# A change to a kernel

A Trainium2 kernel in raw Bass. Each change is traced through the code before it is run; then its result is given, and at the end why.

## The inputs

From the reference program:

~~~python
D_MODEL = 1024
BATCH = 1
SEQ = 256
DEPTH = 1
GRID_W = 64
HEAD_DIM = 64
NA_HEADS = 8
NA_WIN_H = 8
NA_WIN_W = 16
GQA_HEADS = 8
GQA_KV_HEADS = 2
Q_BLOCK = 128
ROPE_THETA = 10000.0
PEER_HEADS = 8
PEER_NKEYS = 128
PEER_EXPERTS = PEER_NKEYS * PEER_NKEYS
PEER_QDIM = 256
PEER_HALF = PEER_QDIM // 2
PEER_TOPK = 16
PEER_CHUNK = 128
EPS = 1e-6
NA_WIDTH = NA_HEADS * HEAD_DIM
GQA_Q_WIDTH = GQA_HEADS * HEAD_DIM
GQA_KV_WIDTH = GQA_KV_HEADS * HEAD_DIM
IN_SPLITS = (NA_WIDTH, NA_WIDTH, NA_WIDTH, GQA_Q_WIDTH, GQA_KV_WIDTH, GQA_KV_WIDTH, D_MODEL, D_MODEL)
IN_WIDTH = sum(IN_SPLITS)
IN_SPLIT_POINTS = tuple(int(p) for p in np.cumsum(IN_SPLITS)[:-1])
GDN_HEADS = 4
GDN_DK = 128
GDN_DV = 128
HG_HEADS = 4
HG_DK = 128
HG_DV = 128
GDN_QK = GDN_HEADS * GDN_DK
GDN_V = GDN_HEADS * GDN_DV
HG_K = HG_HEADS * HG_DK
HG_V = HG_HEADS * HG_DV
D_MIX = GDN_V + HG_V
D_IN = 2 * GDN_QK + 2 * GDN_V + 2 * GDN_HEADS + 2 * HG_K + 2 * HG_V
CONV_K = 4
CHUNK = 64
N_EXPERTS = 64
def setup_inputs(seed=0):
    out = dict(first_inputs(seed))
    for name, value in second_inputs(seed + 1).items():
        if name != "x":
            out[name + "_2"] = value
    return out
def setup_inputs(seed=0):
    import zlib
    import numpy as np
    out = dict(_drawn_inputs(seed))
    spreads = {}
    factors = {'norm1_w_2': 3.744,
     'gdn_norm_w_2': 34.458,
     'hg_lb_2': 8.0,
     'hg_norm_w_2': 28.356,
     'final_norm_w_2': 8.798,
     'norm2_w_2': 8.0,
     'router_bias_2': 7.302}
    for name, (base, spread) in spreads.items():
        noise = np.random.default_rng([zlib.crc32(name.encode()), seed]).standard_normal(out[name].shape)
        drawn = base * np.exp(spread * noise) if base else spread * noise
        out[name] = jnp.asarray(drawn.astype(out[name].dtype))
    for name, factor in factors.items():
        out[name] = (out[name] * factor).astype(out[name].dtype)
    return out
~~~

## The kernel

This version passes the check below. Parts that the changes do not touch are left out, as marked.

~~~python
from contextlib import ExitStack
import numpy as np
import concourse.bass as bass
from concourse import mybir
F32 = mybir.dt.float32
F32R = mybir.dt.float32r
U32 = mybir.dt.uint32
I32 = mybir.dt.int32
BF16 = mybir.dt.bfloat16
ALU = mybir.AluOpType
ACT = mybir.ActivationFunctionType
AX = mybir.AxisListType.X
P = 128
SLOT = 2048
NS = 4
NEG = -1e30
LOW = -3e38
EPS = 1e-6
PASSES = ((0, 0), (0, 1), (1, 0))
CONSTS = [("ident", 128), ("ones", 128), ("triu", 128), ("level", 7 * 128), ("sel", 4 * 128), ("cos", 128),
          ("sin", 128), ("iota", 128), ("eps", 1), ("one", 1), ("strict", 128), ("tok", 2), ("tok8", 2)]
VECS = [("c", 8), ("conv", 48), ("lb", 8), ("w8", 64), ("alog", 4), ("dt", 4)]
# ... lines 23 to 25 left out
    at, out = 0, {}
# ... lines 27 to 29 left out
    return out, at
CO, CN = offsets(CONSTS)
VO, VN = offsets(VECS)
# ... lines 33 to 45 stand in the diff
    def __init__(self, nc, ctx):
        self.nc, self.ctx, self.made = nc, ctx, {}
    def base(self, name):
# ... lines 49 to 54 left out
class Own:
    def __init__(self, eng, sems, name):
        self.e, self.sems, self.name, self.count, self.at = eng, sems, name, {}, None
    def step(self, inst, signal=None):
        signal = signal or self.name
        self.count[signal] = self.count.get(signal, 0) + 1
        inst.then_inc(self.sems(signal), 1)
        self.at = (signal, self.count[signal])
    def last(self):
        if self.at:
            self.wait_ge(*self.at)
    def wait_ge(self, signal, value):
        self.e.wait_ge(self.sems(signal), self.sems.base(signal) + value)
    def pass_fence(self):
        self.last()
        self.e.sem_inc(self.sems("fence"), 1)
    def fence(self, n, others):
        self.last()
        self.e.sem_inc(self.sems("fence"), 1)
        self.e.wait_ge(self.sems("fence"), n)
class Arena:
    def __init__(self, t, size):
        self.t, self.size, self.at = t, size, 0
# ... lines 78 to 89 left out
def program(nc, I, out):
    ctx = ExitStack()
    with ctx:
# ... lines 93 to 97 left out
        modrow = nc.dram_tensor("modrow", [1, 4096], F32, kind="Internal").ap()
# ... lines 99 to 107 left out
        big = whole.enter_context(nc.sbuf_tensor("big", [P, SIZE], F32))
        with ExitStack() as early:
            HTR0, WR0 = place_pairs(early, 0)
# ... lines 111 to 128 left out
        mem = Arena(big, SIZE)
        ring = mem(NS, SLOT)
        X = mem(2, 1024)
        CST = mem(CN)
        VEC = mem(VN)
        SM = mem(192)
# ... lines 135 to 147 left out
        def bc(a, shape):
            return a.to_broadcast(shape)
        ident, ones, eps, iota = const("ident"), const("ones"), const("eps"), const("iota")
# ... lines 151 to 154 left out
        units, at = [], {}
# ... lines 156 to 158 left out
        LIN = {"w_in": 0, "w_q": 17, "w_in2": 25, "w_out2": 41}
        LO = {"w_in": 0, "w_in2": 17, "w_out2": 33}
        def low_done(name, j):
            return ("query lo", 2 * j + 2) if name == "w_q" else ("lin lo", 2 * (LO[name] + j) + 2)
        def linear_units(name, n):
            for j in range(n):
                unit((name, j), I[name][j], low_done(name, j))
# ... lines 166 to 171 left out
        seq_at = {x: q for q, x in enumerate(seq)}
        def half_done(kind, i):
            q = seq_at[(kind, i)]
            return ("p lo pool", q + 1) if q < POOLED else ("p lo", q + 1 - POOLED)
        def u_unit(m):
            unit(("u", m), I["peer"][2 * m:2 * m + 2, :, 0:1024].rearrange("a p n -> p a n"), half_done("u", 2 * m + 1))
        ada = [(k, j) for j in range(3) for k in range(8)]
        def ada_unit(n):
# ... lines 180 to 192 stand in the diff
        for m in range(64):
            unit(("v", m), I["peer"][2 * m:2 * m + 2, :, 1024:2048].rearrange("a p n -> p a n"), half_done("v", 2 * m + 1))
            if NA // 2 + m < 64:
                u_unit(NA // 2 + m)
        for j in range(16):
            unit(("w_in2", j), I["w_in2"][j], low_done("w_in2", j))
            if 7 <= j < 15:
                ada_unit(16 + j - 7)
# ... lines 201 to 204 left out
        before = len(units)
# ... lines 206 to 226 left out
        def bank(b):
            return ps[:, b, :]
        def half_(t):
            return slice(t * 128, (t + 1) * 128)
        def tiles(b, m=2):
            return ps[:, b, :].rearrange("p (m n) -> p m n", m=m)
# ... lines 233 to 240 left out
        def scaled_V(V, call, t, dst, src, gain, signal=None):
            V.wait_ge("root", 2 * call + t + 1)
# ... lines 243 to 255 left out
        def turn_A(A, call, pairs):
            for t in range(2):
                for q in range(2):
                    A.wait_ge("turned", 4 * call + 2 * t + q + 1)
                    A.step(A.e.activation(pairs[:, 0, 4 * q:4 * q + 4, half_(t)], tiles(2 * t + q, 4), ACT.Copy), "turn hi")
        def turn_whole_A(A, call, whole, pair=None):
            for t in range(2):
                for q in range(2):
                    A.wait_ge("turned", 4 * call + 2 * t + q + 1)
# ... lines 265 to 274 left out
        def split_A(A, WR, name, j):
            u, n = LIN[name] + j, at[(name, j)]
            landed(A, n)
            if name == "w_in2" and j == 1:
                A.wait_ge("p used", len(seq))
            if j >= 2:
                A.wait_ge("lin mm", u - 1)
            for i in range(2):
                A.step(A.e.activation(WR[:, 2 * (u % 2) + i, 0, :], placed(n)[:, i * 1024:(i + 1) * 1024], ACT.Copy),
                       "lin hi")
        def split_V(V, WR, name, j):
            u, n = LIN[name] + j, at[(name, j)]
            landed(V, n)
            for i in range(2):
                V.wait_ge("lin hi", 2 * u + i + 1)
                V.step(V.e.tensor_tensor(WR[:, 2 * (u % 2) + i, 1, :], placed(n)[:, i * 1024:(i + 1) * 1024],
                                         WR[:, 2 * (u % 2) + i, 0, :].bitcast(F32), ALU.subtract), "lin lo")
        def linear_T(T, HTR, WR, name, j, by_token, b):
            u = LIN[name] + j
            T.wait_ge(*low_done(name, j))
            for m in range(2):
                for k in range(8):
                    w = WR[:, 2 * (u % 2) + k // 4, :, :]
                    for i, (x, y) in enumerate(PASSES):
                        if by_token:
                            l, r = HTR[:, x, k, m * 128:(m + 1) * 128], w[:, y, (k % 4) * 256:(k % 4 + 1) * 256]
                        else:
                            o = (k % 4) * 256 + m * 128
                            l, r = w[:, x, o:o + 128], HTR[:, y, k, :]
                        inst = T.e.matmul(bank(b)[:, m * 256:(m + 1) * 256], l, r, start=k == 0 and i == 0,
                                          stop=k == 7 and i == 2)
            T.step(inst, "lin mm")
        mem.at = base0
# ... lines 308 to 310 left out
        mem.at = base0
# ... lines 312 to 314 left out
        QK = mem(2, 10, 64)
        VB = mem(2, 128)
        SG = mem(8, 2, 256)
        BIAS = mem(2, 8, 256)
        RW = mem(128)
# ... lines 320 to 325 stand in the diff
        mem.at = mark2 + 7936
        MOD0 = mem(4096)
        EMPTY = mem(64)
        assert mem.at <= SIZE
        def ada_V(V, n, dst):
            k, u = ada[n][0], at[("w_ada", n)]
            landed(V, u)
            V.last()
            V.step(V.e.scalar_tensor_tensor(out=dst, in0=placed(u), scalar=CA_[:, k:k + 1], in1=dst, op0=ALU.mult,
                                            op1=ALU.add), "mod part")
        def first_G(G):
            G.step(G.e.memset(MOD0, 0.0))
            G.last()
            G.e.dma_start(MOD0[0:1, :], I["b_ada"][:, 0:4096]).then_inc(s("b_ada"), 16)
            G.wait_ge("empty", 1)
            G.e.dma_start(lists.rearrange("(p e) o -> p (e o)", e=64), EMPTY.bitcast(U32)).then_inc(s("emptied"), 16)
        def first_A(A):
# ... lines 343 to 346 left out
            A.step(A.e.activation(SM[:, 180:181], eps, ACT.Sqrt))
            A.wait_ge("x", 16)
            roots_A(A, 0, X, JK0, None)
            split_A(A, WR0, "w_in", 0)
            turn_A(A, 0, HTR0)
            A.fence(3, 3)
        def first_V(V):
# ... lines 354 to 359 left out
            split_V(V, WR0, "w_in", 0)
            turn_V(V, 0, HTR0)
            V.fence(3, 3)
        def first_T(T):
# ... lines 364 to 398 stand in the diff
                    V.step(V.e.tensor_copy(KA[:, 2 * j - 4:2 * j - 2, :], p), "w_in ev v")
                elif 4 <= j < 6:
                    V.step(V.e.tensor_copy(VA[:, :, (j - 4) * 256:(j - 3) * 256], p), "w_in ev v")
# ... lines 402 to 436 stand in the diff
            q5 = QK.rearrange("p t h (a b c) -> p t h a b c", a=2, b=2)
            r5 = R1.rearrange("p t h (a b c) -> p t h a b c", a=2, b=2)
            for b_ in range(2):
# ... lines 440 to 489 stand in the diff
        SB = mem(2, 256)
        EB = mem(4, 256)
        ET = mem(3, 256)
        MG = mem(8, 256)
        TM = mem(2, 512)
        MX = SM[:, 32:64]
# ... lines 496 to 502 stand in the diff
                    lo = 64 * (h % 2)
# ... lines 504 to 519 stand in the diff
                    T.step(inst, "weights turned")
                if i >= 3:
                    j = i - 3
# ... lines 523 to 560 stand in the diff
                    m = MX[:, i:i + 1]
                    V.wait_ge("scores", i + 1)
# ... lines 563 to 580 stand in the diff
                    g = j // 8
                    r = SM[:, 100:108]
                    V.wait_ge("exp", j + 1)
                    V.step(V.e.reciprocal(r, LS[:, j - 7:j + 1]))
                    V.wait_ge("values", j + 1)
                    if g:
                        V.wait_ge("yk turned", g)
                    V.last()
                    V.step(V.e.tensor_tensor(YK.rearrange("p (h d) -> p h d", h=8),
# ... lines 590 to 598 stand in the diff
                    landed(T, at[("w_pa", j)])
                    landed(T, at[("w_pb", j)])
                if c >= 4:
                    T.wait_ge("gated", c - 3)
                for w, name in enumerate(("w_pa", "w_pb")):
                    wv = placed(at[(name, j)]).rearrange("p (k n) -> p k n", k=4)
                    for k in range(4):
                        inst = T.e.matmul(bank(c % 4)[:, w * 256:(w + 1) * 256], wv[:, k, m * 128:(m + 1) * 128],
                                          YT[:, w, k, :], start=k == 0, stop=k == 3)
                T.step(inst, "merge mm")
            T.wait_ge("merged", 8)
            for j in range(4):
# ... lines 611 to 613 left out
                for m in range(2):
                    for k in range(8):
# ... lines 616 to 625 stand in the diff
                V.step(V.e.tensor_tensor(t1, bank(c % 4), SG[:, c, :, :].rearrange("p w n -> p (w n)"), ALU.mult), "gated")
                V.last()
                V.step(V.e.tensor_tensor(MG[:, c, :], t1[:, 0:256], t1[:, 256:512], ALU.add), "merged")
            for j in range(4):
# ... lines 630 to 635 stand in the diff
            for j in range(2):
                split_A(A, WR0, "w_q", j)
            A.fence(9, 3)
        mem.at = base
# ... lines 640 to 643 left out
        mem.at = base0
# ... lines 645 to 654 left out
        mem.at = base0 + (NA - SHIFT) * 256 - 9984
# ... lines 656 to 679 left out
        def raw_of(q):
            kind, i = seq[q]
            return placed(at[(kind, i // 2)])[:, (i % 2) * 1024:(i % 2 + 1) * 1024]
        def best16(V, rows):
# ... lines 684 to 687 left out
            yield 1.0
            for n, (sc, s2, v0, v1, i0, i1) in enumerate(rows):
# ... lines 690 to 692 left out
            yield 1.0
            for sc, s2, v0, v1, i0, i1 in rows:
                V.step(V.e.max_index(out=i0, in_max=v0, in_values=sc))
            yield 1.0
            for n, (sc, s2, v0, v1, i0, i1) in enumerate(rows):
# ... lines 698 to 700 left out
            yield 1.0
            for n, (sc, s2, v0, v1, i0, i1) in enumerate(rows):
                V.wait_ge(seconds[0], seconds[1] - len(rows) + n + 1)
# ... lines 704 to 709 stand in the diff
            for j in range(8):
                if j >= 4:
                    T.wait_ge("qp", j - 3)
                linear_T(T, HTR0, WR0, "w_q", j, False, 2 * j % 8)
                T.wait_ge("qp", j + 1)
                if j >= 4:
                    T.wait_ge("key scores", j - 3)
# ... lines 717 to 720 left out
                                          SK[:, 2 * j + p_, :], start=True, stop=True)
                T.step(inst, "key mm")
# ... lines 723 to 728 stand in the diff
            for j in range(8):
                if 2 <= j + 1 < 8:
                    split_A(A, WR0, "w_q", j + 1)
                elif j + 1 == 8:
                    half_A(A, 0)
                    half_A(A, 1)
                A.wait_ge("lin mm", LIN["w_q"] + j + 1)
                if j >= 2:
                    A.wait_ge("key mm", j - 1)
                A.step(A.e.activation(QP[:, j % 2, :, :], tiles(2 * j % 8), ACT.Copy), "qp")
                A.wait_ge("key mm", j + 1)
                A.step(A.e.activation(SCR[:, :, 2 * j:2 * j + 2, :],
                                      bank((2 * j + 1) % 8).rearrange("p (t a n) -> p t a n", t=2, a=2), ACT.Copy),
                       "key scores")
        def keys_G(G):
            for j in range(8):
                u, n = LIN["w_q"] + j, at[("w_q", j)]
                landed(G, n)
                for i in range(2):
                    G.wait_ge("lin hi", 2 * u + i + 1)
                    G.step(G.e.tensor_tensor(WR0[:, 2 * (u % 2) + i, 1, :], placed(n)[:, i * 1024:(i + 1) * 1024],
# ... lines 750 to 761 left out
        def best_keys_V(V, j):
            V.wait_ge("key scores", j + 1)
            return best16(V, [(SCR[:, t_, hp, :], S20[:, 2 * t_ + hp % 2, 0:128], TV[:, t_, hp, 0:8], TV[:, t_, hp, 8:16],
                               TI[:, t_, hp, 0:8], TI[:, t_, hp, 8:16]) for t_ in range(2) for hp in (2 * j, 2 * j + 1)])
        def best_pairs_V(V, g):
# ... lines 767 to 770 left out
            V.wait_ge("key scores", 8)
# ... lines 772 to 800 left out
        def gates_V(V, g):
# ... lines 802 to 804 left out
            V.wait_ge("best exp", g + 1)
# ... lines 806 to 812 left out
        def quad_V(V, n):
            b = quad_buffer(n)
            V.wait_ge("turned choices", n // 32 + 1)
            if n >= 2:
                V.wait_ge("quad mm", n - 1)
# ... lines 818 to 822 left out
        mem.at = base
# ... lines 824 to 828 left out
        mem.at = SIZE - 2048
        HT2 = mem(8, 256)
        def half_A(A, q):
            landed(A, at[(seq[q][0], seq[q][1] // 2)])
            if q < 4:
                A.wait_ge("lin mm", LIN["w_q"] + (7 if q < 2 else 8))
# ... lines 835 to 844 left out
        def peer_T(T):
            T.wait_ge("key scores", 8)
            for q, (kind, i) in enumerate(seq):
# ... lines 848 to 874 left out
                if kind == "u" and i < NA:
                    for n in QUADS_OF[i]:
                        T.wait_ge("quad", n + 1)
                        if n >= 2:
                            T.wait_ge("quad ev", n - 1)
# ... lines 880 to 885 left out
        def peer_A(A):
            for q, (kind, i) in enumerate(seq):
# ... lines 888 to 895 left out
                if kind == "u":
                    for g in [g for g in EXP_AT if EXP_AT[g] == i]:
                        A.wait_ge("best", g + 1)
                        e = GV_[:, g // 2, 64 * (g % 2):64 * (g % 2) + 64]
                        A.step(A.e.activation(e, e, ACT.Exp), "best exp")
                    if i - SHIFT == early_slot:
                        A.wait_ge("choices", 2)
# ... lines 903 to 906 left out
                    if i in TURN_AT:
                        t_ = TURN_AT.index(i)
                        A.wait_ge("choices", t_ + 1)
# ... lines 910 to 912 left out
                    for n in QUADS_OF[i] if i < NA else ():
                        r = n // 4
                        A.wait_ge("quad mm", n + 1)
# ... lines 916 to 930 left out
        def peer_V(V):
# ... lines 932 to 978 left out
            V.wait_ge("mod back", 16)
# ... lines 980 to 988 left out
        def peer_G(G):
# ... lines 990 to 992 left out
            for r in range(16):
                G.wait_ge("quad ev", 4 * r + 4)
# ... lines 995 to 997 left out
            for m in range(16):
# ... lines 999 to 1003 left out
                if m == 9:
                    G.wait_ge("mod stored", 16)
                    G.wait_ge("hid lo", 60)
                    G.e.dma_start(MOD[:, 0:4096], bc(modrow, [P, 4096])).then_inc(s("mod back"), 16)
# ... lines 1008 to 1029 left out
        mem.at = base
# ... lines 1031 to 1036 left out
        QKV = mem(12, 256)
# ... lines 1038 to 1044 left out
        mem.at = SIZE - 2048
# ... lines 1046 to 1049 left out
        LBV, OML = SM[:, 140:144], SM[:, 144:148]
# ... lines 1051 to 1056 left out
        QN, KN = QKV[:, 0:4, :], QKV[:, 4:8, :]
# ... lines 1058 to 1063 left out
        def w_in2_T(T):
            for j in range(16):
# ... lines 1066 to 1088 left out
                if 6 <= j < 10:
                    for n in (2 * j - 12, 2 * j - 11):
                        T.wait_ge("diagonal", n + 1)
                        if n >= 3:
                            T.wait_ge("spread ev" if n < 7 else "lengths", n - 2 if n < 7 else n - 6)
                        T.step(T.e.matmul(bank(1 + n % 3), ones, DIAG[:, n % 2, :, :].rearrange("p h n -> p (h n)"),
                                          start=True, stop=True), "spread")
            T.wait_ge("mod part", 24)
# ... lines 1097 to 1101 left out
        def w_in2_A(A):
            A.wait_ge("mod 2 zero", 1)
            A.e.dma_start(MOD2[0:1, :], I["b_ada"][:, 4096:6144]).then_inc(s("b_ada 2"), 16)
            A.wait_ge("lb diff", 1)
# ... lines 1106 to 1108 left out
            for j in range(16):
# ... lines 1110 to 1115 left out
                A.wait_ge("lin mm", LIN["w_in2"] + j + 1)
# ... lines 1117 to 1153 left out
                if j == 9:
                    A.wait_ge("lb", 1)
                    A.last()
                    for c in range(4):
                        A.step(A.e.activation(LF[:, c, :], LF[:, c, :], ACT.Ln, scale=OML[:, c:c + 1],
                                              bias=LBV[:, c:c + 1]), "forget")
            for n in range(4):
                A.wait_ge("mod tail", n + 1)
# ... lines 1162 to 1164 left out
        def w_in2_V(V):
            lb = vec("lb")
# ... lines 1167 to 1183 left out
            V.wait_ge("lb exp", 1)
# ... lines 1185 to 1190 left out
            V.step(V.e.tensor_scalar(OML, LBV, -1.0, 1.0, ALU.mult, ALU.add), "lb")
            for j in range(16):
                if 2 <= j + 1 < 16:
                    split_V(V, WR0, "w_in2", j + 1)
                if j < 6:
                    V.wait_ge("w_in2 ev a", j + 1)
# ... lines 1197 to 1243 left out
                if 10 <= j < 12:
                    V.wait_ge("lin mm", LIN["w_in2"] + j + 1)
# ... lines 1246 to 1270 left out
        def forget_T(T):
# ... lines 1272 to 1301 left out
            T.wait_ge("h ss", 1)
# ... lines 1303 to 1311 left out
        def forget_V(V):
# ... lines 1313 to 1318 left out
            for k in range(7):
# ... lines 1320 to 1329 left out
                V.wait_ge("h exp", k + 1)
# ... lines 1331 to 1343 left out
            V.wait_ge("h eb exp", 1)
            V.step(V.e.tensor_tensor(H_EB[:, :, 128:256], H_EB[:, :, 128:256], QB[:, :, 128:256], ALU.mult))
            yield
            V.wait_ge("h eb exp", 2)
# ... lines 1348 to 1370 left out
        def forget_G(G):
            for k in range(7):
                G.wait_ge("h exp", k + 1)
# ... lines 1374 to 1376 left out
        mem.at = mark3
# ... lines 1378 to 1395 left out
        def delta_T(T):
            other = forget_T(T)
            for q in range(3):
                for h in range(4):
                    src = QKV[:, 8 + h, q * 128:(q + 1) * 128] if q < 2 else KN[:, h, 0:128]
# ... lines 1401 to 1403 left out
            for t in range(2):
                for i, rhs in enumerate((KBT, QN)):
                    if t and i:
                        T.wait_ge("vt", 1)
# ... lines 1408 to 1411 left out
            for k in range(7):
                for t in range(2):
                    T.wait_ge("lmk", 2 * k + t + 1)
                    if k:
                        T.wait_ge("xx", 2 * k + t - 1)
                    elif t:
                        T.wait_ge("vt", 2)
# ... lines 1419 to 1423 left out
                for t in range(2):
                    T.wait_ge("xx", 2 * k + t + 1)
                    if k == 0 and t == 0:
                        T.wait_ge("vt", 3)
# ... lines 1428 to 1435 left out
            for t in range(2):
                if t:
                    T.wait_ge("g ss", 1)
# ... lines 1439 to 1447 left out
                T.wait_ge("xx", 14 + t + 1)
# ... lines 1449 to 1463 left out
        def delta_A(A):
            other = forget_A(A)
            A.step(A.e.activation(EG, GROW[:, :, 128:256], ACT.Exp), "g eg")
            for q in range(3):
                A.wait_ge("v turned", q + 1)
# ... lines 1469 to 1471 left out
            A.wait_ge("tl", 1)
# ... lines 1473 to 1492 left out
        def delta_V(V):
# ... lines 1494 to 1499 left out
            V.wait_ge("vt", 2)
# ... lines 1501 to 1505 left out
            V.wait_ge("tl exp", 1)
            V.wait_ge("vt", 3)
            V.step(V.e.tensor_tensor(heads(KTOK), heads(KTOK), bc(TL.unsqueeze(2), [P, 4, 128]), ALU.mult), "g kt")
            for t in range(2):
# ... lines 1510 to 1512 left out
                V.wait_ge("dt exp", t + 1)
# ... lines 1514 to 1538 left out
            for t in range(2):
# ... lines 1540 to 1547 left out
                if t == 0:
                    V.wait_ge("g ss mm", 1)
# ... lines 1550 to 1553 left out
        mem.at = mark3
# ... lines 1555 to 1575 left out
        def back_V(V):
            V.wait_ge("row gdn", 32)
            for t in range(2):
# ... lines 1579 to 1584 left out
                V.wait_ge("o root", 2 * t + 1)
# ... lines 1586 to 1595 left out
                V.wait_ge("o root", 2 * t + 2)
# ... lines 1597 to 1607 left out
            for j in range(4):
# ... lines 1609 to 1611 left out
                V.wait_ge("lin mm", LIN["w_out2"] + j + 1)
# ... lines 1613 to 1624 left out
        mem.size = CUT
        mem.at = base
# ... lines 1627 to 1662 left out
        def router_A(A):
            A.e.dma_start(WRT, I["router"].rearrange("p (k n) -> p k n", k=8)).then_inc(s("router"), 16)
# ... lines 1665 to 1673 left out
            A.e.dma_start(gscratch, GTT[0:64, :]).then_inc(s("gates stored"), 16)
            A.fence(33, 3)
        def router_T(T):
            T.wait_ge("xn", 10)
            turn_T(T, 4, XN4)
            T.wait_ge("router", 16)
# ... lines 1680 to 1705 left out
        def router_V(V):
# ... lines 1707 to 1774 left out
            V.wait_ge("gates turned", 1)
# ... lines 1776 to 1818 left out
        mem.at = mem_ways
# ... lines 1820 to 1942 left out
        def slots_A(A):
# ... lines 1944 to 1951 left out
            for i in range(65):
# ... lines 1953 to 1959 left out
                if i:
                    A.wait_ge("hidden turned", i)
# ... lines 1962 to 1985 left out
        def slots_V(V):
# ... lines 1987 to 1993 left out
            for i in range(65):
                if i < 64:
# ... lines 1996 to 1998 left out
                    if i >= 2:
                        V.wait_ge("hidden turned", i - 1)
# ... lines 2001 to 2052 left out
        mem.at = mem_ways
# ... lines 2054 to 2112 left out
        def dense_G(G):
            G.wait_ge("gates stored", 16)
# ... lines 2115 to 2120 left out
        mem.at = mem_ways
# ... lines 2122 to 2153 left out
                stream(S, dense, before + NS, len(dense))
        @block.tensor
        def _(eng):
# ... lines 2157 to 2163 stand in the diff
            peer_T(T)
            between_T(T)
            w_in2_T(T)
# ... lines 2167 to 2174 left out
                dense_T(Own(eng, s, "tensor dense"))
        @block.vector
        def _(eng):
# ... lines 2178 to 2184 stand in the diff
            peer_V(V)
            between_V(V)
            w_in2_V(V)
# ... lines 2188 to 2195 left out
            final_V(V)
        @block.scalar
        def _(eng):
# ... lines 2199 to 2205 stand in the diff
            peer_A(A)
            between_A(A)
            w_in2_A(A)
# ... lines 2209 to 2268 left out
def layout(x):
# ... lines 2270 to 2290 left out
    bias = np.full((4, 64, 8, 4, 64), NEG, np.float32)
# ... lines 2292 to 2321 left out
    arrays, I = {}, {}
# ... lines 2323 to 2325 left out
        I[name] = nc.dram_tensor(f"in_{name}", a.shape, _mybir.dt.from_np(a.dtype), kind="ExternalInput").ap()
# ... lines 2327 to 2330 left out
~~~

## The check

Each version is built for the chip and then run in the instruction-level simulator with its race detector on. The run must end, and the outputs must be finite and agree with the reference within bounds. A version can fail by a data race, a semaphore race, a deadlock, NaN or inf, wrong values, a read of memory that it has not written, or a refusal by the build. The simulator fills memory that was never written with NaN and refuses most reads of bytes that still belong to an earlier tile.

## Change 1, to the kernel above

~~~diff
--- before.py
+++ after.py
@@ -33,13 +33,13 @@
 RO, RN = offsets(ROWS)
 CONTINUES = {"row rope": ("row n", 16), "row n2": ("row n", 48), "row nf": ("row n", 64), "row gdn": ("row n", 96),
              "row r": ("x", 16), "row fin": ("row n", 128), "subkeys": ("bias", 16),
-             "router": ("bias", 32), "h exp": ("exp", 32), "xx": ("et a", 16), "lb exp": ("best exp", 4),
-             "tl exp": ("best exp", 5), "dt exp": ("best exp", 6), "o root": ("rope root", 1), "vt": ("qp", 8),
+             "router": ("bias", 32), "h exp": ("exp", 32), "xx": ("et a", 24), "lb exp": ("best exp", 4),
+             "tl exp": ("best exp", 5), "dt exp": ("best exp", 6), "o root": ("rope root", 3), "vt": ("qp", 8),
              "shared act": ("c act", 1), "h mm": ("scores", 32), "v turned": ("weights turned", 32),
              "gates turned": ("yk turned", 4), "kk": ("merge mm", 8), "g out": ("out mm", 4), "sums": ("key mm", 8),
              "logits": ("mod mm", 8), "lmk": ("max", 32), "lb": ("yk", 4),
              "x back": ("x kept", 16), "gates block 0": ("spilled 0", 128), "gates block 1": ("spilled 1", 128),
-             "choices": ("rope turned", 2), "turned choices": ("mod", 8), "quad": ("yt", 4), "quad mm": ("values", 32),
+             "choices": ("rope turned", 3), "sig": ("w_in ev a", 10), "turned choices": ("mod", 8), "quad": ("yt", 4), "quad mm": ("values", 32),
              "quad ev": ("key scores", 8), "h qe": ("gated", 8), "updated": ("merged", 8),
              "entered": ("b_ada", 16), "d act": ("sl", 0), "d gated": ("hd", 0), "d down": ("yb", 0)}
 class Sems:
@@ -180,13 +180,15 @@
             unit(("w_ada", n), I["w_ada"][ada[n][0], ada[n][1]], ("mod part", n + 1))
         for j in range(17):
             unit(("w_in", j), I["w_in"][j], low_done("w_in", j))
-            if j:
-                ada_unit(j - 1)
+            for n in (j - 1,) if 1 <= j < 9 else (8, 9) if j == 12 else (j - 3,) if j > 12 else ():
+                ada_unit(n)
         for j in range(2):
             unit(("w_pa", j), I["w_pa"][j], ("merge mm", 4 * j + 4))
             unit(("w_pb", j), I["w_pb"][j], ("merge mm", 4 * j + 4))
         for j in range(4):
             unit(("w_out", j), I["w_out"][j], ("out mm", j + 1))
+            if 1 <= j < 3:
+                ada_unit(13 + j)
         linear_units("w_q", 8)
         for m in range(64):
             u_unit(m) if m < NA // 2 else None
@@ -320,6 +322,7 @@
         QT = mem(4, 256)
         KT = mem(2, 256)
         mark2 = mem.at
+        mem.at = mark2 + 4864
         R1 = mem(2, 10, 64)
         R2 = mem(2, 12, 64)
         CA_ = SM[:, 120:128]
@@ -364,35 +367,30 @@
             T.wait_ge("const", 16)
             turn_T(T, 0, XN0)
             T.fence(3, 3)
-        def w_in_freed(j):
-            return ("w_in ev a", j + 1) if j < 2 else ("w_in ev v", j - 1) if j < 9 else ("w_in ev a", j - 6)
         def w_in_T(T):
-            for j in range(17):
-                if j >= 8:
-                    T.wait_ge(*w_in_freed(j - 8))
-                linear_T(T, HTR0, WR0, "w_in", j, 4 <= j < 9, j % 8)
+            for j in range(9):
+                if j == 8:
+                    T.wait_ge("w_in ev v", 1)
+                linear_T(T, HTR0, WR0, "w_in", j, 4 <= j, 2 if j == 8 else j)
         def w_in_A(A):
             A.e.dma_start(BIAS, I["na_bias"]).then_inc(s("bias"), 16)
             A.e.dma_start(RW[:, 0:64], row("qn")).then_inc(s("row rope"), 16)
             A.e.dma_start(RW[:, 64:128], row("kn")).then_inc(s("row rope"), 16)
             A.wait_ge("vec", 16)
-            for j in range(17):
-                if j + 1 < 17:
-                    split_A(A, WR0, "w_in", j + 1)
+            for j in range(9):
+                split_A(A, WR0, "w_in", j + 1)
                 if j == 0:
                     A.step(A.e.activation(CA_, vec("c"), ACT.Silu), "c act")
                 if j < 2:
                     A.wait_ge("lin mm", j + 1)
                     A.step(A.e.activation(QA[:, 2 * j:2 * j + 2, :], tiles(j % 8), ACT.Copy, scale=0.125), "w_in ev a")
-                elif j >= 9:
-                    A.wait_ge("lin mm", j + 1)
-                    w, c = (j - 9) // 4, (j - 9) % 4
-                    A.step(A.e.activation(SG[:, 2 * c:2 * c + 2, w, :], tiles(j % 8), ACT.Sigmoid), "w_in ev a")
+        def part_V(V, n):
+            m = ada[n][1] * 2048
+            ada_V(V, n, MOD0[:, m:m + 2048])
         def w_in_V(V):
-            for j in range(17):
-                if j + 1 < 17:
-                    split_V(V, WR0, "w_in", j + 1)
-                p = tiles(j % 8)
+            for j in range(9):
+                split_V(V, WR0, "w_in", j + 1)
+                p = tiles(2 if j == 8 else j)
                 if 2 <= j < 9:
                     V.wait_ge("lin mm", j + 1)
                 if 2 <= j < 4:
@@ -402,35 +400,38 @@
                 elif 6 <= j < 8:
                     V.step(V.e.tensor_copy(QK[:, :, 4 * j - 24:4 * j - 20, :],
                                            p.rearrange("p t (h d) -> p t h d", d=64)), "w_in ev v")
+                    if j == 7:
+                        squares_V(V, slice(0, 8))
                 elif j == 8:
                     V.step(V.e.tensor_copy(QK[:, :, 8:10, :],
                                            p[:, :, 0:128].rearrange("p t (h d) -> p t h d", d=64)))
                     V.step(V.e.tensor_copy(VB[:, :, :], p[:, :, 128:256]), "w_in ev v")
+                    squares_V(V, slice(8, 10), "rope ss")
                 if j == 0:
                     V.wait_ge("c act", 1)
                     V.wait_ge("b_ada", 16)
-                if j < 16:
-                    m = ada[j][1] * 2048
-                    ada_V(V, j, MOD0[:, m:m + 2048])
-        ss = SM[:, 16:36]
-        MOD_BANKS = (0, 1, 2, 7)
+                if j < 8:
+                    part_V(V, j)
+        ss = SM[:, 16:36].rearrange("p (t h) -> p t h", t=2)
+        def squares_V(V, hs, signal=None):
+            V.last()
+            V.step(V.e.tensor_tensor(R1[:, :, hs, :], QK[:, :, hs, :], QK[:, :, hs, :], ALU.mult))
+            V.last()
+            V.step(V.e.tensor_reduce(ss[:, :, hs], R1[:, :, hs, :], AX, ALU.add), signal)
         def rope_V(V):
+            V.wait_ge("rope root", 1)
             V.wait_ge("row rope", 32)
-            q = QK.rearrange("p t h d -> p (t h) d")
-            r1 = R1.rearrange("p t h d -> p (t h) d")
-            V.last()
-            V.step(V.e.tensor_tensor(r1, q, q, ALU.mult))
-            V.last()
-            V.step(V.e.tensor_reduce(ss, r1, AX, ALU.add), "rope ss")
-            V.wait_ge("rope root", 1)
             V.step(V.e.reciprocal(ss, ss))
-            V.last()
-            V.step(V.e.tensor_tensor(q, q, bc(ss.unsqueeze(2), [P, 20, 64]), ALU.mult))
+            yield
+            V.last()
+            V.step(V.e.tensor_tensor(QK, QK, bc(ss.unsqueeze(3), [P, 2, 10, 64]), ALU.mult))
+            yield
             V.last()
             for hs, o in ((slice(0, 8), 0), (slice(8, 10), 64)):
                 V.step(V.e.tensor_tensor(QK[:, :, hs, :], QK[:, :, hs, :],
                                          bc(RW[:, o:o + 64].unsqueeze(1).unsqueeze(1), [P, 2, hs.stop - hs.start, 64]),
                                          ALU.mult))
+            yield
             V.last()
             cos = const("cos").rearrange("p (t d) -> p t d", t=2)
             sin = const("sin").rearrange("p (t a b c) -> p t a b c", t=2, a=2, b=2)
@@ -440,50 +441,56 @@
                 for a_ in range(2):
                     V.step(V.e.tensor_tensor(r5[:, :, :, a_, b_, :], q5[:, :, :, a_, 1 - b_, :],
                                              bc(sin[:, :, a_, b_, :].unsqueeze(2), [P, 2, 10, 16]), ALU.mult))
+                yield
             V.step(V.e.tensor_tensor(R2[:, :, 0:10, :], QK, bc(cos.unsqueeze(2), [P, 2, 10, 64]), ALU.mult))
+            yield
             V.last()
             V.step(V.e.tensor_tensor(R2[:, :, 0:10, :], R2[:, :, 0:10, :], R1, ALU.add))
+            yield
             V.last()
             V.step(V.e.tensor_copy(R2[:, :, 10:11, :], R2[:, :, 9:10, :]))
             V.step(V.e.tensor_copy(R2[:, :, 11:12, :], R2[:, :, 8:9, :]), "rope")
-            for t in range(2):
-                V.wait_ge("rope turned", t + 1)
-                V.step(V.e.tensor_copy(KT[:, :, t * 128:(t + 1) * 128],
-                                       bank(4 + 2 * t)[:, 0:256].rearrange("p (j n) -> p j n", j=2)))
-            V.fence(6, 3)
-        def rope_A(A):
-            A.wait_ge("rope ss", 1)
-            A.step(A.e.activation(ss, ss, ACT.Sqrt, bias=eps, scale=1.0 / 64), "rope root")
-            for n in range(8):
-                A.wait_ge("mod mm", n + 1)
-                A.step(A.e.activation(MOD0[0:1, n * 512:(n + 1) * 512], bank(MOD_BANKS[n % 4])[0:1, :], ACT.Copy), "mod")
-            A.last()
-            A.e.dma_start(modrow, MOD0[0:1, :]).then_inc(s("mod stored"), 16)
-            for t in range(2):
-                A.wait_ge("rope turned", t + 1)
-                A.step(A.e.activation(QT[:, :, t * 128:(t + 1) * 128], tiles(3 + 2 * t, 4), ACT.Copy, scale=0.125))
-            A.fence(6, 3)
-        def rope_T(T):
-            for j in range(11, 17):
-                T.wait_ge(*w_in_freed(j))
-            T.wait_ge(*w_in_freed(9))
-            T.wait_ge(*w_in_freed(10))
-            T.wait_ge("mod part", 16)
-            for n in range(8):
-                if n >= 4:
-                    T.wait_ge("mod", n - 3)
-                T.step(T.e.matmul(bank(MOD_BANKS[n % 4]), ones, MOD0[:, n * 512:(n + 1) * 512], start=True, stop=True),
-                       "mod mm")
-            T.wait_ge("rope", 1)
-            for t in range(2):
-                for j in range(4):
-                    T.e.transpose(bank(3 + 2 * t)[:, j * 128:(j + 1) * 128],
-                                  R2[:, t, 2 * j:2 * j + 2, :].rearrange("p h d -> p (h d)"), ident)
-                for j in range(2):
-                    i = T.e.transpose(bank(4 + 2 * t)[:, j * 128:(j + 1) * 128],
-                                      R2[:, t, 8 + 2 * j:10 + 2 * j, :].rearrange("p h d -> p (h d)"), ident)
-                T.step(i, "rope turned")
-            T.fence(6, 3)
+        def rope_T(T, n):
+            for j in range(4):
+                t, h = (n, 2 * j) if n < 2 else (j // 2, 8 + 2 * (j % 2))
+                i = T.e.transpose(bank(5 if n == 1 else 2)[:, j * 128:(j + 1) * 128],
+                                  R2[:, t, h:h + 2, :].rearrange("p h d -> p (h d)"), ident)
+            T.step(i, "rope turned")
+        def rope_A(A, n):
+            A.wait_ge("rope turned", n + 1)
+            A.step(A.e.activation(QT[:, :, n * 128:(n + 1) * 128], tiles(5 if n == 1 else 2, 4), ACT.Copy, scale=0.125),
+                   "rope root")
+        def rope_keys_V(V):
+            V.wait_ge("rope turned", 3)
+            V.step(V.e.tensor_copy(KT.rearrange("p j (t n) -> p t j n", t=2),
+                                   bank(2).rearrange("p (t j n) -> p t j n", t=2, j=2)), "rope")
+        GATE_STEPS = {9: (0, 0, 1, 1), 10: (2, 3, 4, 5), 11: (6, 7, 8, 9), 12: (13, 14, 15, 16), 13: (17, 18, 19, 20),
+                      14: (21, 22, 23, 24), 15: (25, 26, 27, 28), 16: (29, 30, 31, 32)}
+        QUARTERS = {i: [(j, q) for j in GATE_STEPS for q in range(4) if GATE_STEPS[j][q] == i] for i in range(35)}
+        SPLIT_AT = {GATE_STEPS[j][0]: j + 1 for j in range(9, 16) if j != 11} | {6: 12}
+        EMPTY_AT = {GATE_STEPS[j][3] + 1: j for j in GATE_STEPS}
+        PART_AT = {10: 8, 11: 9, 12: 10, 18: 11, 22: 12, 27: 13}
+        GATE_BANK_FREE = {9: ("w_in ev v", 4), 10: ("w_in ev v", 7), 11: ("w_in ev a", 3), 12: ("rope root", 3),
+                          13: ("rope", 2), 14: ("w_in ev a", 6), 15: ("w_in ev a", 7), 16: ("w_in ev a", 8)}
+        def gate_bank(j):
+            return 5 if j in (9, 11, 12, 14, 16) else 2
+        def quarter_T(T, j, q):
+            if q == 0:
+                T.wait_ge(*low_done("w_in", j))
+                T.wait_ge(*GATE_BANK_FREE[j])
+            m = q // 2
+            for k in range(4 * (q % 2), 4 * (q % 2) + 4):
+                w = WR0[:, 2 * (j % 2) + k // 4, :, :]
+                for i, (x, y) in enumerate(PASSES):
+                    o = (k % 4) * 256 + m * 128
+                    inst = T.e.matmul(bank(gate_bank(j))[:, m * 256:(m + 1) * 256], w[:, x, o:o + 128], HTR0[:, y, k, :],
+                                      start=k == 0 and i == 0, stop=k == 7 and i == 2)
+            if q == 3:
+                T.step(inst, "lin mm")
+        def gate_A(A, j):
+            w, c = (j - 9) // 4, (j - 9) % 4
+            A.wait_ge("lin mm", j + 1)
+            A.step(A.e.activation(SG[:, 2 * c:2 * c + 2, w, :], tiles(gate_bank(j)), ACT.Copy), "w_in ev a")
         mem.at = mark2
         YT = mem(2, 4, 256)
         YK = mem(512)
@@ -496,7 +503,11 @@
         LS = SM[:, 64:96]
         work = [(kind, t, h) for kind in range(2) for t in range(2) for h in range(8)]
         NW_ = len(work)
+        def copied(j):
+            return ("et a", j + 1) if j < 16 else ("et a", 16 + (j - 16) // 2 + 1) if j % 2 else ("et v", (j - 16) // 2 + 1)
         def attend_T(T):
+            T.wait_ge("w_in ev a", 2)
+            T.wait_ge("w_in ev v", 2)
             for i in range(NW_ + 3):
                 if i < NW_:
                     kind, t, h = work[i]
@@ -504,16 +515,21 @@
                     if kind == 0:
                         q, k = QA[lo:lo + 64, h // 2, t * 128:(t + 1) * 128], KA[lo:lo + 64, h // 2, :]
                     else:
+                        if i == 16:
+                            T.wait_ge("rope root", 3)
+                            T.wait_ge("rope", 2)
                         q = QT[lo:lo + 64, h // 2, t * 128:(t + 1) * 128]
                         k = KT[lo:lo + 64, 0 if h // 4 == h % 2 else 1, :]
-                    if i >= 3:
-                        T.wait_ge("exp", i - 2)
-                    T.step(T.e.matmul(bank(i % 3)[:, 0:256], q, k, start=True, stop=True), "scores")
+                    if i >= 2:
+                        T.wait_ge("exp", i - 1)
+                    T.step(T.e.matmul(bank(i % 2)[:, 0:256], q, k, start=True, stop=True), "scores")
                 if 2 <= i <= NW_ + 1:
                     j = i - 2
+                    if j == 0:
+                        T.wait_ge("w_in ev v", 6)
                     T.wait_ge("exp", j + 1)
                     if j >= 2:
-                        T.wait_ge("et a" if j % 2 else "et v", j // 2)
+                        T.wait_ge(*copied(j - 2))
                     for k in range(2):
                         inst = T.e.transpose(bank(3 + j % 2)[:, k * 128:(k + 1) * 128],
                                              EB[:, j % 4, k * 128:(k + 1) * 128], ident)
@@ -523,38 +539,61 @@
                     kind, t, h = work[j]
                     g = j // 8
                     if h == 0 and g >= 2:
-                        T.wait_ge("yk", g - 1)
-                    T.wait_ge("et a" if j % 2 else "et v", j // 2 + 1)
+                        T.wait_ge("yt", g - 1)
+                    T.wait_ge(*copied(j))
                     for k in range(2):
                         v = VA[:, k, h * 64:(h + 1) * 64] if kind == 0 else VB[:, k, (h // 4) * 64:(h // 4 + 1) * 64]
                         inst = T.e.matmul(bank(6 + g % 2)[:, h * 64:(h + 1) * 64], ET[:, j % 3, k * 128:(k + 1) * 128],
                                           v, start=k == 0, stop=k == 1)
                     T.step(inst, "values")
-                    if h == 7:
-                        T.wait_ge("yk", g + 1)
-                        if g:
-                            T.wait_ge("yt", g)
-                        for c in range(4):
-                            inst = T.e.transpose(bank(5)[:, c * 128:(c + 1) * 128], YK[:, c * 128:(c + 1) * 128], ident)
-                        T.step(inst, "yk turned")
+                for j, q in QUARTERS[i]:
+                    quarter_T(T, j, q)
+                if i == 9:
+                    T.wait_ge("rope", 1)
+                    T.wait_ge("w_in ev a", 4)
+                    rope_T(T, 0)
+                if i == 11:
+                    T.wait_ge("w_in ev a", 5)
+                    rope_T(T, 1)
+                    T.wait_ge("rope root", 2)
+                    rope_T(T, 2)
+                if i >= 3 and work[i - 3][2] == 7:
+                    g = (i - 3) // 8
+                    T.wait_ge("yk", g + 1)
+                    for c in range(4):
+                        inst = T.e.transpose(bank(6 + g % 2)[:, c * 128:(c + 1) * 128], YK[:, c * 128:(c + 1) * 128], ident)
+                    T.step(inst, "yk turned")
         def attend_A(A):
+            A.wait_ge("rope ss", 1)
+            A.step(A.e.activation(ss, ss, ACT.Sqrt, bias=eps, scale=1.0 / 64), "rope root")
             for i in range(NW_ + 3):
                 if i < NW_:
                     kind, t, h = work[i]
-                    src = SB[:, i % 2, :] if kind == 0 else bank(i % 3)[:, 0:256]
+                    src = SB[:, i % 2, :] if kind == 0 else bank(i % 2)[:, 0:256]
                     A.wait_ge("max", i + 1)
                     if i >= 4:
                         A.wait_ge("weights turned", i - 3)
                     A.step(A.e.activation(EB[:, i % 4, :], src, ACT.Exp, bias=MX[:, i:i + 1], accum_out=LS[:, i:i + 1]),
                            "exp")
-                if 2 <= i <= NW_ + 1 and i % 2:
+                if 2 <= i <= NW_ + 1 and copied(i - 2)[0] == "et a":
                     j = i - 2
                     A.wait_ge("weights turned", j + 1)
                     if j >= 3:
                         A.wait_ge("values", j - 2)
                     A.step(A.e.activation(ET[:, j % 3, :], bank(3 + j % 2)[:, 0:256], ACT.Copy), "et a")
+                if i in EMPTY_AT:
+                    gate_A(A, EMPTY_AT[i])
+                if i in SPLIT_AT:
+                    split_A(A, WR0, "w_in", SPLIT_AT[i])
+                if i in (10, 12):
+                    rope_A(A, (i - 10) // 2)
+            A.last()
+            for c in range(4):
+                g = SG[:, 2 * c:2 * c + 2, :, :].rearrange("p c w n -> p (c w n)")
+                A.step(A.e.activation(g, g, ACT.Sigmoid), "sig")
         def attend_V(V):
             V.wait_ge("bias", 16)
+            turning = rope_V(V)
             for i in range(NW_ + 3):
                 if i < NW_:
                     kind, t, h = work[i]
@@ -563,18 +602,26 @@
                     if kind == 0:
                         if i >= 2:
                             V.wait_ge("exp", i - 1)
-                        V.step(V.e.tensor_tensor_reduce(SB[:, i % 2, :], bank(i % 3)[:, 0:256], BIAS[:, t, h, :], 1.0,
+                        V.step(V.e.tensor_tensor_reduce(SB[:, i % 2, :], bank(i % 2)[:, 0:256], BIAS[:, t, h, :], 1.0,
                                                         LOW, ALU.add, ALU.max, m))
                     else:
-                        V.step(V.e.tensor_reduce(m, bank(i % 3)[:, 0:256], AX, ALU.max))
+                        V.step(V.e.tensor_reduce(m, bank(i % 2)[:, 0:256], AX, ALU.max))
                     V.last()
                     V.step(V.e.tensor_scalar(m, m, -1.0, None, ALU.mult), "max")
-                if 2 <= i <= NW_ + 1 and i % 2 == 0:
+                if 2 <= i <= NW_ + 1 and copied(i - 2)[0] == "et v":
                     j = i - 2
                     V.wait_ge("weights turned", j + 1)
                     if j >= 3:
                         V.wait_ge("values", j - 2)
                     V.step(V.e.tensor_copy(ET[:, j % 3, :], bank(3 + j % 2)[:, 0:256]), "et v")
+                if i in SPLIT_AT:
+                    split_V(V, WR0, "w_in", SPLIT_AT[i])
+                if i:
+                    next(turning, None)
+                if i == 12:
+                    rope_keys_V(V)
+                if i in PART_AT:
+                    part_V(V, PART_AT[i])
                 if i >= 3 and work[i - 3][2] == 7:
                     j = i - 3
                     kind, t, h = work[j]
@@ -590,9 +637,12 @@
                                              bank(6 + g % 2).rearrange("p (h d) -> p h d", h=8),
                                              bc(r.unsqueeze(2), [P, 8, 64]), ALU.mult), "yk")
                     V.wait_ge("yk turned", g + 1)
-                    V.step(V.e.tensor_copy(YT[:, kind, :, t * 128:(t + 1) * 128], tiles(5, 4)), "yt")
+                    V.step(V.e.tensor_copy(YT[:, kind, :, t * 128:(t + 1) * 128], tiles(6 + g % 2, 4)), "yt")
+        def sum_T(T, n):
+            T.step(T.e.matmul(bank(n), ones, MOD0[:, n * 512:(n + 1) * 512], start=True, stop=True), "mod mm")
         def merge_T(T):
             T.wait_ge("yt", 4)
+            T.wait_ge("w_in ev a", 10)
             for c in range(8):
                 j, m = c // 4, c % 4
                 if m == 0:
@@ -616,10 +666,13 @@
                         inst = T.e.matmul(bank(4 + j)[:, m * 256:(m + 1) * 256], MG[:, k, m * 128:(m + 1) * 128],
                                           w[:, k, :], start=k == 0, stop=k == 7)
                 T.step(inst, "out mm")
+            T.wait_ge("mod part", 16)
+            for n in range(4):
+                sum_T(T, n)
             T.fence(9, 3)
         def merge_V(V):
-            V.wait_ge("w_in ev a", 10)
             for c in range(8):
+                V.wait_ge("sig", c // 2 + 1)
                 t1 = TM[:, c % 2, :]
                 V.wait_ge("merge mm", c + 1)
                 V.last()
@@ -630,6 +683,8 @@
                 o = X[:, :, j * 256:(j + 1) * 256]
                 V.wait_ge("out mm", j + 1)
                 V.step(V.e.tensor_tensor(o, o, tiles(4 + j), ALU.add))
+                if j < 2:
+                    part_V(V, 14 + j)
             V.fence(9, 3)
         def merge_A(A):
             A.step(A.e.activation(SM[:, 180:181], eps, ACT.Sqrt))
@@ -704,6 +759,9 @@
                 V.step(V.e.max_index(out=i1, in_max=v1, in_values=s2))
             yield 1.0
         def keys_T(T):
+            for n in range(4, 8):
+                sum_T(T, n)
+            T.wait_ge("mod", 4)
             turn_T(T, 1, XN1)
             T.fence(12, 3)
             T.wait_ge("subkeys", 16)
@@ -723,6 +781,11 @@
         def keys_A(A):
             A.e.dma_start(NR1, row("n2")).then_inc(s("row n2"), 16)
             roots_A(A, 1, X, JK1, None)
+            for n in range(8):
+                A.wait_ge("mod mm", n + 1)
+                A.step(A.e.activation(MOD0[0:1, n * 512:(n + 1) * 512], bank(n)[0:1, :], ACT.Copy), "mod")
+            A.last()
+            A.e.dma_start(modrow, MOD0[0:1, :]).then_inc(s("mod stored"), 16)
             turn_A(A, 1, HTR0)
             A.fence(12, 3)
             A.e.dma_start(SK, I["subkeys"].rearrange("p (a b) -> p a b", a=16)).then_inc(s("subkeys"), 16)
@@ -2157,7 +2220,7 @@
             T = Own(eng, s, "tensor")
             first_T(T)
             w_in_T(T)
-            rope_T(T)
+            T.pass_fence()
             attend_T(T)
             merge_T(T)
             keys_T(T)
@@ -2178,7 +2241,7 @@
             V = Own(eng, s, "vector")
             first_V(V)
             w_in_V(V)
-            rope_V(V)
+            V.pass_fence()
             attend_V(V)
             merge_V(V)
             keys_V(V)
@@ -2199,7 +2262,7 @@
             A = Own(eng, s, "scalar")
             first_A(A)
             w_in_A(A)
-            rope_A(A)
+            A.pass_fence()
             attend_A(A)
             merge_A(A)
             keys_A(A)
~~~

### Trace

1. Hunks in order.
 - CONTINUES: "xx" after "et a" 24, "o root" after "rope root" 3, "choices" after "rope turned" 3, new "sig" after "w_in ev a" 10.
 - Units: `w_ada` 8 to 15 stream later.
 - R1 and R2 move to mark2+4864.
 - `w_in_T`/`w_in_A`/`w_in_V` stop at j=8; tile 8 goes to bank 2.
 - `ss` becomes a [2,10] view of SM[:, 16:36]; the squares move into `w_in_V`.
 - `rope_V` becomes a generator; `rope_T(n)` and `rope_A(n)` use banks 2 and 5.
 - Gate tiles 9 to 16 run in quarters inside attention, banks 5 and 2.
 - Scores use banks 0 and 1; transposed weights are copied by `copied(j)`; YK turns into bank 6+g%2.
 - SG holds raw copies, with the Sigmoid afterwards under "sig".
 - Parts 14 and 15 and the mod sums move into merge and keys.
 - Fence 6 becomes `pass_fence`, which increments and does not wait.

2. Do the fences still count? Each engine adds 1 and waits for 3, adds 1 without waiting, then adds 1 and waits for 9. No engine can add more than 3 before the wait for 9, so 9 needs all of them. The increments of `pass_fence` come after 3 has been reached. The fence semaphore is sound, but no fence now holds attention behind the rope work. Every buffer the two share needs its own order.

3. Counts behind CONTINUES.
 - "et a": 16 tiles for j<16 plus 8 odd ones make 24.
 - "rope root": one Sqrt plus `rope_A(0)` and `rope_A(1)` make 3.
 - "rope turned": n=0, 1, 2 make 3.
 - "w_in ev a": tiles 0 and 1 plus 8 gates make 10.
 - "mod" and "mod mm" stay at 8.

 All agree.

4. Ring of 4 slots. Units number w_in 9 to 12 as 17 to 20, ada 8 and 9 as 21 and 22, w_in 13 as 23, ada 10 as 24. `PART_AT` 10 reads unit 21, which needs unit 17 freed ("lin lo" 20, done in `w_in_V`). `PART_AT` 12 reads unit 24, which needs unit 20, split at i=6. The split at i=25 reads unit 29, which needs unit 25, split at i=17. In merge, ada 14 (37) needs unit 33, freed by "merge mm" 8; ada 15 (39) needs unit 35, freed by "out mm" 1. No cycle appears.

5. PSUM. Bank 2 passes from tile 2 ("w_in ev v" 1) to tile 8 ("w_in ev v" 7), gate 10 ("w_in ev a" 4), `rope_T(0)`, `rope_T(2)` ("rope root" 2), gate 13 ("rope" 2) and gate 15 ("w_in ev a" 7). Bank 5 passes from tile 5 ("w_in ev v" 4) to gate 9, gate 11 ("w_in ev a" 3), `rope_T(1)` ("w_in ev a" 5), gate 12 ("rope root" 3), gate 14 ("w_in ev a" 6) and gate 16 ("w_in ev a" 8). Each takeover waits for its reader. Scores bank i%2 waits "exp" i-1, so item i-2 has been read. Bank 6+g%2 is reused by group g+2 after "yt" g-1, in the code's numbering.

6. SBUF columns at mark2: YT 0 to 2048, YK to 2560, SB to 3072, EB to 4096, ET to 4864, MG to 6912, TM to 7936. R1 takes 4864 to 6144 and R2 6144 to 7680. They share bytes only with MG and TM. Those are written by the vector engine in merge, after `V.wait_ge("rope turned", 3)` in `rope_keys_V`. The large buffers are kept apart.

7. Small columns of SM: does what rope keeps there meet what attention keeps there? `ss = SM[:, 16:36]` covers columns 16 to 35. `MX = SM[:, 32:64]` covers 32 to 63, and `LS = SM[:, 64:96]` follows. Columns 32 to 35 belong to both: flat items 16 to 19 of `ss` (t=1, h=6 to 9) and MX of i=0 to 3. In the old version `rope_V` ended with `V.fence(6, 3)` before attention wrote MX, so the lifetimes did not meet. That fence is gone.

8. Trace of the accesses to column 32.
 - Vector: `squares_V(V, slice(8, 10), "rope ss")` finishes `ss`. After `V.pass_fence()`, `attend_V` waits for "bias" 16 and builds the generator, which runs nothing until its first `next`.
 - Vector, i=0: `m = MX[:, i:i + 1]` is column 32. The engine waits for "scores" 1, then `tensor_tensor_reduce(..., m)` writes column 32 and `tensor_scalar(m, m, -1.0, ...)` reads and rewrites it with signal "max".
 - Scalar: `A.wait_ge("rope ss", 1)`, then `activation(ss, ss, ACT.Sqrt, ...)`, signal "rope root", reads and writes columns 16 to 35.

9. Is there a hidden order between the Sqrt and the write at i=0? The vector engine's first wait on "rope root" is inside `rope_V`, entered by `if i: next(turning, None)`, hence at i=1 after both MX 0 and MX 1 were written. "scores" 1 comes from the tensor engine, whose waits before it are "w_in ev a" 2 and "w_in ev v" 2; neither follows the Sqrt. "bias" is a DMA started at the head of `w_in_A`. From the scalar side the Sqrt waits only for "rope ss", and "max" is waited for after it. Nothing orders the two. The overview page of the Trainium skill says the engines run in parallel and meet only through semaphores, and that unsynced concurrent access to one memory is a real hazard.

10. What follows in values? If the Sqrt runs first, column 32 then holds -max when `reciprocal(ss, ss)` runs at i=1; column 33 holds MX 1. The query heads 6 and 7 of t=1 are scaled by wrong factors. If the Sqrt runs second, it may take the root of a negative number and spoil the exp bias. The reciprocal at i=1 also rewrites columns 32 to 35, while the scalar engine's exp of item 0 or 1 may be reading its bias there; "max" 2 has already been signalled by then. That is a second unordered pair.

11. Remaining places. SG: the copies are followed by `A.last()` and the Sigmoid, and merge waits "sig" c//2+1, so it is ordered. WR0 for `w_q`: the scalar engine waited "lin mm" 17 in `gate_A(16)` first. In keys, `T.wait_ge("mod", 4)` frees banks 0 to 3 before `turn_T`, and banks 4 to 7 were emptied before fence 9. The layout of the keys buffers against MOD0 stands in lines left out.

12. Weighing: counts, ring and banks hold; the SM overlap does not. The unordered pair on columns 32 to 35 exists on every schedule, at the start of attention, well before any output is compared; the wrong values or NaN would come later. The forecast is a data race between the scalar engine's Sqrt over `ss` and the vector engine's write of MX 0.

Verdict before the run: it fails with a data race (chance of passing: 4 in 100).

### Result

The version failed with a data race.

~~~text
RaceCondition: Single-core race (core 0)
WRITE(big) without proper synchronization with prior op WRITE(big) which is Activation instruction #39, but this WRITE is only synchronized with Activation instructions through #38.
Prior Instruction I-23578 : ACT Activation wait:S[s_rope_ss]>=1 out=[dt.float32@big_set+12702:[[39880, 128], [1, 20]]] in=[dt.float32@big_set+12702:[[39880, 128], [1, 20]], dt.float32@big_set+12416:[[39880, 128], [1, 1]], 0.015625, 0] func=ActivationFunctionType.Sqrt  update:S[s_rope_root]++1
Current Instruction I-17722 : DVE TENSOR_TENSOR_REDUCE_ADD_MAX wait:S[s_scores]>=1 out=[dt.float32@big_set+29902:[[39880, 128], [1, 256]], dt.float32@big_set+12718:[[39880, 128], [1, 1]]] in=[dt.float32@ps_set:[[4096, 128], [1, 256]], dt.float32@big_set+21582:[[39880, 128], [1, 256]], -300000000000000000000000000000000000000, 1] isa_opcode=174 verify=True op_name=TENSOR_TENSOR_REDUCE_ADD_MAX rd1_en=True subdim=0 shape=CustomDveShape.TTSS imm2=0.0 row=1 perf_max=0 stateful=False 
~~~

## Trying a fix

Steps 7 to 10 found it. The prior op, I-23578, is the Sqrt over 20 columns from 12702; the current op, I-17722, writes MX 0 at 12718, the seventeenth of them, after only "scores" 1. Separate bytes cure every such pair and keep the overlap; the printed gap between R2 and MOD0 has room.

~~~diff
--- before.py
+++ after.py
@@ -326,4 +326,5 @@
         R1 = mem(2, 10, 64)
         R2 = mem(2, 12, 64)
+        ss = mem(2, 10)
         CA_ = SM[:, 120:128]
         mem.at = mark2 + 7936
@@ -413,5 +414,4 @@
                 if j < 8:
                     part_V(V, j)
-        ss = SM[:, 16:36].rearrange("p (t h) -> p t h", t=2)
         def squares_V(V, hs, signal=None):
             V.last()
~~~

`ss` now takes mark2+7680 to 7700, between R2 and MOD0 at 7936. MX, LS and the exp biases no longer meet it. Only TM reuses the bytes, in merge, on the vector engine, which waited for "rope root" 1 and finished the reciprocal and multiply long before. All 20 columns are written before "rope ss". The main risk is a second fault hidden by the first: MOD0 now lives into keys, whose layout is left out. Chance of passing: 77 in 100.

The patched version passed the check.

The pass confirms that `ss` off the columns of MX ends the race, and that the hidden fault the forecast feared over MOD0 did not show; it was not run on a chip. The patch cures the fault, and its 20 floats lie in a gap that, in the printed layout, only TM uses later. "scores" 1 is the wait printed on the op; `V.wait_ge("bias", 16)` also comes before it on the vector engine, but does not follow the Sqrt. "Only TM reuses the bytes" covers printed lines alone; later layouts are left out.

## Why change 1 failed

Before the change the same columns overlapped, but `rope_V` waited for "rope root" and ended with `V.fence(6, 3)` before attention wrote MX. `pass_fence` waits for no other engine. The deciding rule, that engines meet only through semaphores, is on the overview page of the Trainium skill, which calls such unsynced access a real hazard. A chip would be exposed too (not run).

The trace in hindsight. Steps 7 to 9 decided it.

Step 5 is false in "reused by group g+2 after "yt" g-1": the code makes group g wait for g-1, so group g+2 waits for g+1. The order still holds.

Step 10 is incomplete: with the Sqrt first, column 34 is also spoiled, because MX 2 is written at i=2 before the multiply by `ss`, so key head 8 of t=1 joins heads 6 and 7.

Step 10's second pair, the reciprocal against the exp bias, follows from the code but the message does not name it; the patched version lacks it, as `ss` has left MX.

The pass of the patched version supports the counts, the ring and bank orders and the SBUF columns of steps 3 to 6 in the simulator. Step 11 leans on `turn_T`, which is left out.

To carry over. When a fence between two phases becomes a signal without a wait, list all the memory each phase uses, small scratch columns included. For each overlap in SBUF, check that semaphores, or on one engine an explicit drain, still order every two accesses, those of one engine included, of which at least one is a write, or give the two uses separate bytes; in PSUM, check also every two accesses from different engines to one bank and quadrant, reads included.
